# Attention loop: four score banks, relocated value and square-sum PSUM banks; early load of the first output-projection weight quarter into the gain/bias rows

A Trainium2 kernel in raw Bass, reviewed for correctness before it was run.

## The reference

~~~python
import math
import jax, jax.numpy as jnp
from jax import lax
import numpy as np
D_MODEL = 1024
BATCH = 1
SEQ = 512
DEPTH = 1
DEC_BATCH = 1
DEC_SEQ = 512
PAST_LEN = 128
HEAD_DIM = 64
N_HEADS = 8
N_KV_HEADS = 2
GROUP = N_HEADS // N_KV_HEADS
WINDOW = 128
BLOCK = 128
NUM_BUCKETS = 32
MAX_DISTANCE = 128
F_GROUPS = 4
F_CH = 128
ATTN_W = N_HEADS * HEAD_DIM
FOUR_W = F_GROUPS * F_CH
MIX_W = ATTN_W + FOUR_W
Q_COLS = ATTN_W
KV_COLS = N_KV_HEADS * HEAD_DIM
IN_COLS = Q_COLS + 2 * KV_COLS + FOUR_W
D_FF = 2816
CONV_W = 3
EPS = 1e-5
ALPHA = (2.0 * DEPTH) ** 0.25
BETA = (8.0 * DEPTH) ** -0.25
kernel_name = "hybrid_swa_fnet_convffn_encoder"
def layer_norm(x, g, b):
    xf = x.astype(jnp.float32)
    mu = jnp.mean(xf, axis=-1, keepdims=True)
    var = jnp.mean(jnp.square(xf - mu), axis=-1, keepdims=True)
    y = (xf - mu) * lax.rsqrt(var + EPS) * g.astype(jnp.float32) + b.astype(jnp.float32)
    return y.astype(x.dtype)
def rms_norm(x, g):
    xf = x.astype(jnp.float32)
    y = xf * lax.rsqrt(jnp.mean(jnp.square(xf), axis=-1, keepdims=True) + EPS) * g.astype(jnp.float32)
    return y.astype(x.dtype)
def t5_bucket(rel):
    nb = NUM_BUCKETS // 2
    ret = jnp.where(rel > 0, nb, 0)
    n = jnp.abs(rel)
    max_exact = nb // 2
    nf = jnp.maximum(n, 1).astype(jnp.float32)
    large = max_exact + (jnp.log(nf / max_exact) / math.log(MAX_DISTANCE / max_exact)
                         * (nb - max_exact)).astype(jnp.int32)
    large = jnp.minimum(large, nb - 1)
    return ret + jnp.where(n < max_exact, n, large)
def windowed_gqa(q, k, v, rel_table, sink):
    B, S, H, hd = q.shape
    nblk = S // BLOCK
    nkeys = 3 * BLOCK
    pad = ((0, 0), (BLOCK, BLOCK), (0, 0), (0, 0))
    kp = jnp.pad(k, pad)
    vp = jnp.pad(v, pad)
    qb = q.reshape(B, nblk, BLOCK, N_KV_HEADS, GROUP, hd).transpose(1, 0, 2, 3, 4, 5)
    band_rel = (jnp.arange(nkeys, dtype=jnp.int32)[None, :] - BLOCK) - jnp.arange(BLOCK, dtype=jnp.int32)[:, None]
    in_window = jnp.abs(band_rel) <= WINDOW
    bias = rel_table[t5_bucket(band_rel)].astype(jnp.float32)
    bias = bias.transpose(2, 0, 1).reshape(N_KV_HEADS, GROUP, BLOCK, nkeys)
    sink_f = sink.astype(jnp.float32).reshape(N_KV_HEADS, GROUP, 1)
    scale = HEAD_DIM ** -0.5
    def one_block(args):
        q_blk, i = args
        start = i * BLOCK
        k_blk = lax.dynamic_slice_in_dim(kp, start, nkeys, axis=1)
        v_blk = lax.dynamic_slice_in_dim(vp, start, nkeys, axis=1)
        kpos = start - BLOCK + jnp.arange(nkeys, dtype=jnp.int32)
        valid = in_window & ((kpos >= 0) & (kpos < S))[None, :]
        logits = jnp.einsum('bqkgd,bjkd->bkgqj', q_blk, k_blk,
                            preferred_element_type=jnp.float32) * scale + bias
        logits = jnp.where(valid, logits, -jnp.inf)
        m = jnp.maximum(jnp.max(logits, axis=-1), sink_f)
        p = jnp.exp(logits - m[..., None])
        denom = jnp.sum(p, axis=-1) + jnp.exp(sink_f - m)
        probs = p / denom[..., None]
        out = jnp.einsum('bkgqj,bjkd->bqkgd', probs, v_blk.astype(jnp.float32))
        return out.astype(q.dtype)
    out = lax.map(one_block, (qb, jnp.arange(nblk, dtype=jnp.int32)))
    return out.transpose(1, 0, 2, 3, 4, 5).reshape(B, S, H * hd)
def fourier_mix(u, w_f):
    B, S, _ = u.shape
    ug = u.reshape(B, S, F_GROUPS, F_CH).astype(jnp.float32)
    z = jnp.fft.fftn(ug, axes=(1, 3), norm="ortho").real
    y = jnp.einsum('bsgc,gcd->bsgd', z, w_f.astype(jnp.float32))
    return y.reshape(B, S, FOUR_W).astype(u.dtype)
def conv_ffn(x, w_up, conv_w, conv_b, w_down):
    h = x @ w_up
    C = h.shape[-1]
    h = lax.conv_general_dilated(h, conv_w.reshape(CONV_W, 1, C).astype(h.dtype),
                                 window_strides=(1,), padding='SAME',
                                 dimension_numbers=('NWC', 'WIO', 'NWC'),
                                 feature_group_count=C) + conv_b
    a, u = jnp.split(h, 2, axis=-1)
    return (jax.nn.gelu(a, approximate=False) * u) @ w_down
def encoder_layer(x, rel_table, w_in, sink, w_f, g_attn, g_four, w_o,
                  ln1_g, ln1_b, w_up, conv_w, conv_b, w_down, ln2_g, ln2_b):
    B, S, _ = x.shape
    h = x @ w_in
    q, k, v, f = jnp.split(h, [Q_COLS, Q_COLS + KV_COLS, Q_COLS + 2 * KV_COLS], axis=-1)
    q = q.reshape(B, S, N_HEADS, HEAD_DIM)
    k = k.reshape(B, S, N_KV_HEADS, HEAD_DIM)
    v = v.reshape(B, S, N_KV_HEADS, HEAD_DIM)
    attn = windowed_gqa(q, k, v, rel_table, sink)
    four = fourier_mix(f, w_f)
    mix = jnp.concatenate([rms_norm(attn, g_attn), rms_norm(four, g_four)], axis=-1) @ w_o
    x = layer_norm(ALPHA * x + mix, ln1_g, ln1_b)
    x = layer_norm(ALPHA * x + conv_ffn(x, w_up, conv_w, conv_b, w_down), ln2_g, ln2_b)
    return x
def encode(x, ln_in_g, ln_in_b, rel_table, w_in, attn_sink, w_fourier, g_attn, g_fourier,
           w_o, ln1_g, ln1_b, w_up, conv_w, conv_b, w_down, ln2_g, ln2_b):
    x = layer_norm(x, ln_in_g, ln_in_b)
    for l in range(DEPTH):
        x = encoder_layer(x, rel_table, w_in[l], attn_sink[l], w_fourier[l], g_attn[l], g_fourier[l],
                          w_o[l], ln1_g[l], ln1_b[l], w_up[l], conv_w[l], conv_b[l], w_down[l],
                          ln2_g[l], ln2_b[l])
    return x
def setup_inputs(seed: int = 0) -> dict:
    key = jax.random.key(seed)
    ks = jax.random.split(key, 24)
    f32 = jnp.float32
    nrm = lambda k, shape, s: jax.random.normal(k, shape, f32) * s
    w_qk = nrm(ks[2], (DEPTH, D_MODEL, Q_COLS + KV_COLS), D_MODEL ** -0.5)
    w_v = nrm(ks[3], (DEPTH, D_MODEL, KV_COLS), BETA * D_MODEL ** -0.5)
    w_fin = nrm(ks[4], (DEPTH, D_MODEL, FOUR_W), D_MODEL ** -0.5)
    return {
        "x_prompt": nrm(ks[0], (BATCH, SEQ, D_MODEL), 1.0),
        "x_sample": nrm(ks[1], (DEC_BATCH, DEC_SEQ, D_MODEL), 1.0),
        "ln_in_g": 1.0 + nrm(ks[5], (D_MODEL,), 0.05),
        "ln_in_b": nrm(ks[6], (D_MODEL,), 0.02),
        "rel_table": nrm(ks[7], (NUM_BUCKETS, N_HEADS), 0.5),
        "w_in": jnp.concatenate([w_qk, w_v, w_fin], axis=-1),
        "attn_sink": nrm(ks[8], (DEPTH, N_HEADS), 0.5),
        "w_fourier": nrm(ks[9], (DEPTH, F_GROUPS, F_CH, F_CH), BETA * F_CH ** -0.5),
        "g_attn": 1.0 + nrm(ks[10], (DEPTH, ATTN_W), 0.05),
        "g_fourier": 1.0 + nrm(ks[11], (DEPTH, FOUR_W), 0.05),
        "w_o": nrm(ks[12], (DEPTH, MIX_W, D_MODEL), BETA * MIX_W ** -0.5),
        "ln1_g": 1.0 + nrm(ks[13], (DEPTH, D_MODEL), 0.05),
        "ln1_b": nrm(ks[14], (DEPTH, D_MODEL), 0.02),
        "w_up": nrm(ks[15], (DEPTH, D_MODEL, 2 * D_FF), D_MODEL ** -0.5),
        "conv_w": nrm(ks[16], (DEPTH, CONV_W, 2 * D_FF), CONV_W ** -0.5),
        "conv_b": nrm(ks[17], (DEPTH, 2 * D_FF), 0.02),
        "w_down": nrm(ks[18], (DEPTH, D_FF, D_MODEL), BETA * D_FF ** -0.5),
        "ln2_g": 1.0 + nrm(ks[19], (DEPTH, D_MODEL), 0.05),
        "ln2_b": nrm(ks[20], (DEPTH, D_MODEL), 0.02),
    }
def reference(x_prompt, x_sample, ln_in_g, ln_in_b, rel_table, w_in, attn_sink, w_fourier,
              g_attn, g_fourier, w_o, ln1_g, ln1_b, w_up, conv_w, conv_b, w_down, ln2_g, ln2_b):
    y_prompt = encode(x_prompt, ln_in_g, ln_in_b, rel_table, w_in, attn_sink, w_fourier, g_attn,
                      g_fourier, w_o, ln1_g, ln1_b, w_up, conv_w, conv_b, w_down, ln2_g, ln2_b)
    y_sample = encode(x_sample, ln_in_g, ln_in_b, rel_table, w_in, attn_sink, w_fourier, g_attn,
                      g_fourier, w_o, ln1_g, ln1_b, w_up, conv_w, conv_b, w_down, ln2_g, ln2_b)
    return (y_prompt, y_sample)
_drawn_inputs = setup_inputs
def setup_inputs(seed=0):
    import zlib
    import numpy as np
    out = dict(_drawn_inputs(seed))
    spreads = {}
    factors = {'attn_sink': 27.461,
     'g_attn': 3.241,
     'g_fourier': 3.343,
     'ln1_b': 2.73,
     'conv_b': 6.542,
     'ln2_b': 2.95}
    for name, (base, spread) in spreads.items():
        noise = np.random.default_rng([zlib.crc32(name.encode()), seed]).standard_normal(out[name].shape)
        drawn = base * np.exp(spread * noise) if base else spread * noise
        out[name] = __import__('jax').numpy.asarray(drawn.astype(out[name].dtype))
    for name, factor in factors.items():
        out[name] = (out[name] * factor).astype(out[name].dtype)
    return out
~~~

## The kernel before

This version passed the check below.

Parts that the change does not touch are left out, as marked.

~~~python
import math
from contextlib import ExitStack, contextmanager
import numpy as np
import concourse.bass as bass
from concourse import mybir
F32 = mybir.dt.float32
F32R = mybir.dt.float32r
ALU = mybir.AluOpType
ACT = mybir.ActivationFunctionType
P = 128
D = 1024
SEQ = 512
NSEQ = 2
KT = D // P
TT = NSEQ * SEQ // P
TB = SEQ // P
HD = 64
HEADS = 8
KV = 2
GRP = HEADS // KV
ATTN_W = HEADS * HD
FG = 4
BUCKETS = 32
WINDOW = 128
D_FF = 2816
FT = D_FF // P
CHUNK = 2
CHUNKS = FT // CHUNK
EPS = 1e-5
ALPHA = 2.0 ** 0.25
QK_SCALE = HD ** -0.5
NEG = -1e30
RELS = 512
WO_Q = 256
PAIRS = 5
K_TILE, V_TILE = 8, 9
ORDER = (0, 2, 1, 3)
V_LNIN_G, V_LNIN_B, V_LN1_G, V_LN1_B, V_GMIX = 0, 8, 16, 24, 32
class Chain:
    def __init__(self, eng, sem):
        self.eng, self.sem, self.base, self.k = eng, sem, 0, 0
    def mark(self, ins):
        ins.then_inc(self.sem, 1)
        self.k += 1
    def settle(self):
        self.eng.wait_ge(self.sem, self.base + self.k)
    @contextmanager
    def loop(self, i, start, count, per):
# ... lines 49 to 52 left out
        self.base, self.k = first + count * per, 0
def key_blocks(blk):
    return [kb for kb in (blk - 1, blk, blk + 1) if 0 <= kb < TB]
def pt_before(u):
    return sum(len(key_blocks(v // KV)) for v in range(u))
def build(nc, x_prompt, x_sample, ln_in_g, ln_in_b, rel_table, w_in, attn_sink, w_fourier, g_attn,
          g_fourier, w_o, ln1_g, ln1_b, w_up, conv_w, conv_b, w_down, ln2_g, ln2_b,
          dft_pos, dft_ch, onehot, identity, y_prompt, y_sample):
    base = (nc.sbuf_base + 31) // 32 * 32
    top = {"at": 0}
    def at(name, shape, dt, off):
        return nc.alloc_sbuf_tensor_at(name, shape, dt, offset=base + off)
    def keep(name, shape, dt=F32):
        t = at(name, shape, dt, top["at"])
        top["at"] += (4 * int(np.prod(shape[1:])) + 31) // 32 * 32
        return t
    acc = keep("acc", [P, TT, D])
    gain_bc = keep("gain_bc", [P, D])
    bias_bc = keep("bias_bc", [P, D])
    ident = keep("ident", [P, P])
    vec = keep("vec", [P, 40])
    taps = keep("taps", [P, 2, 88])
    bn = keep("bn", [P, 2, 2, 6])
    mv = keep("mv", [P, TT, 2])
    ve = keep("ve", [P, TT])
    rstd = keep("rstd", [P, TT])
    nmr = keep("nmr", [P, TT])
    half_neg = keep("half_neg", [P, TT])
    sink8 = keep("sink8", [P, HEADS])
    m8 = keep("m8", [P, 2, GRP])
# ... lines 83 to 94 left out
    R = top["at"]
# ... lines 96 to 133 left out
    qk_lo_t = at("qk_lo_t", [P, 5, SEQ], F32R, W0 + 10240)
    vz_hi_t = at("vz_hi_t", [P, TB, 256], F32R, W0 + 20480)
    vz_lo_t = at("vz_lo_t", [P, TB, 256], F32R, W0 + 24576)
    prob = at("prob", [P, 2, GRP, 3 * P], F32, W0 + 28672)
    pT_hi = at("pT_hi", [P, 3, GRP * P], F32R, W0 + 40960)
    pT_lo = at("pT_lo", [P, 3, GRP * P], F32R, W0 + 47104)
    sq = at("sq", [P, GRP * P], F32, W0 + 53248)
    vstage = at("vstage", [P, SEQ], F32, W0 + 55296)
    mix_hi = at("mix_hi", [P, 8, NSEQ, SEQ], F32R, R + 65536)
    mix_lo = at("mix_lo", [P, 8, NSEQ, SEQ], F32R, R + 98304)
    wo_hi_t = [at("wo_hi0", [P, 8, WO_Q], F32R, R + 32768), at("wo_hi1", [P, 8, WO_Q], F32R, R + 131072)]
    wo_lo_t = [at("wo_lo0", [P, 8, WO_Q], F32R, R + 40960), at("wo_lo1", [P, 8, WO_Q], F32R, R + 139264)]
    wo_raw = at("wo_raw", [P, 8, WO_Q], F32, R + 147456)
    yE = at("yE", [P, 2, SEQ], F32, R + 155648)
    up_raw = [at("up_raw0", [P, KT, 2, P], F32, R + 159744), at("up_raw1", [P, KT, 2, P], F32, R + 65536)]
    up_hi_t = [at(f"up_hi{u}", [P, KT, 2, P], F32R, R + 73728 + 16384 * u) for u in range(2)]
    up_lo_t = [at(f"up_lo{u}", [P, KT, 2, P], F32R, R + 81920 + 16384 * u) for u in range(2)]
    dn_raw = at("dn_raw", [P, CHUNK, D], F32, R + 106496)
    dn_hi_t = at("dn_hi_t", [P, CHUNK, D], F32R, R + 114688)
    dn_lo_t = at("dn_lo_t", [P, CHUNK, D], F32R, R + 122880)
    g_hi_t = at("g_hi_t", [P, CHUNK, NSEQ * SEQ], F32R, R + 131072)
    g_lo_t = at("g_lo_t", [P, CHUNK, NSEQ * SEQ], F32R, R + 139264)
    hc = at("hc", [P, 2, NSEQ, SEQ], F32, R + 147456)
    rel_dram = nc.dram_tensor("rel_scratch", [HEADS, P, RELS], F32)
    with ExitStack() as ctx:
        ps = ctx.enter_context(nc.psum_tensor("ps", [P, 8, 512], F32))
        def sem(name):
            return ctx.enter_context(nc.semaphore(name))
        x_in = [sem(f"x_in{t}") for t in range(TT)]
        (ident_in, rows_in, const_in, gb_in, win_in, wo_in, dn_in, rel_out, bias_in, y_out) = [
            sem(n) for n in ("ident_in", "rows_in", "const_in", "gb_in", "win_in", "wo_in", "dn_in",
                             "rel_out", "bias_in", "y_out")]
        up_in = [sem("up_in0"), sem("up_in1")]
        dve_waited, act_waited = sem("dve_waited"), sem("act_waited")
        (dve_chain, halfneg_set, tab_set, var_ready, rstd_ready, norm_ready, rows_ps, vec_ready, xT_ps,
         y_ready, xT_split, win_hi_done, win_lo_done, proj_ps, proj_out, setup_hi, setup_lo,
         setup_ps, ab_hi_done, ab_lo_done, rel_ready, sink_ready, x0_ready, gb_scaled) = [sem(n) for n in (
            "dve_chain", "halfneg_set", "tab_set", "var_ready", "rstd_ready", "norm_ready", "rows_ps",
            "vec_ready", "xT_ps", "y_ready", "xT_split", "win_hi_done", "win_lo_done",
            "proj_ps", "proj_out", "setup_hi", "setup_lo", "setup_ps", "ab_hi_done", "ab_lo_done",
            "rel_ready", "sink_ready", "x0_ready", "gb_scaled")]
        (x32_ready, x_hi, x_lo, ch_ps, uv_hi, uv_lo, pq_ready, uv32_ready, y_ps, ssf_ready, vf_ready,
         rf_ready, y32_ready, yT_ps, yT_out) = [sem(n) for n in (
# ... lines 177 to 200 left out
        def _(sp):
            for t in range(TB):
                sp.dma_start(acc[:, t, :], x_tiles[t]).then_inc(x_in[t], 16)
            for n in range(2):
                sp.dma_start(win_raw[:, :, n, :], win_v[:, :, ATTN_W + n * P:ATTN_W + (n + 1) * P]).then_inc(win_in, 32)
            for t in range(TB, TT):
                sp.dma_start(acc[:, t, :], x_tiles[t]).then_inc(x_in[t], 16)
            with sp.Fori(0, 2) as i:
                sp.wait_ge(win_lo_done, 4 + i * 4)
                for tile in range(2):
                    for kv in range(KV):
                        sp.dma_start(win_raw[:, :, tile, kv * HD:(kv + 1) * HD],
                                     win_v[:, :, bass.ds(i * P + kv * GRP * HD + tile * HD, HD)]).then_inc(win_in, 16)
            with sp.Fori(0, 2) as i:
                sp.wait_ge(win_lo_done, 12 + i * 4)
                for tile in range(2):
                    sp.dma_start(win_raw[:, :, tile, :],
                                 win_v[:, :, bass.ds(i * 256 + ATTN_W + 256 + tile * P, P)]).then_inc(win_in, 32)
            sp.wait_ge(x0_ready, TT)
            sp.dma_start(gain_bc[:], ln1_g.partition_broadcast(P)).then_inc(gb_in, 16)
            sp.dma_start(bias_bc[:], ln1_b.partition_broadcast(P)).then_inc(gb_in, 16)
            sp.wait_ge(ra_ready, NSEQ)
            sp.wait_ge(o_out, NSEQ * TB)
            sp.wait_ge(pv_done, NSEQ * 2 * TB)
            for n in range(4):
                if n:
                    sp.wait_ge(wo_lo, 8 * n)
                cols = slice(n * WO_Q, (n + 1) * WO_Q)
                for kv in range(KV):
                    rows = w_o[0, kv * 256:(kv + 1) * 256, cols].rearrange("(j d) n -> d j n", d=HD)
                    sp.dma_start(wo_raw[kv * HD:(kv + 1) * HD, 0:4, :], rows).then_inc(wo_in, 16)
                sp.dma_start(wo_raw[:, 4:8, :], w_o[0, ATTN_W:D, cols].rearrange("(g d) n -> d g n", d=P)).then_inc(wo_in, 16)
            def load_up(c, u):
                for part in range(2):
                    col = c * (CHUNK * P) + part * D_FF + u * P
                    cs = slice(col, col + P) if isinstance(col, int) else bass.ds(col, P)
                    sp.dma_start(up_raw[u][:, :, part, :], up_v[:, :, cs]).then_inc(up_in[u], 16)
            def load_dn(c):
                rows = slice(c * CHUNK, (c + 1) * CHUNK) if isinstance(c, int) else bass.ds(c * CHUNK, CHUNK)
                sp.dma_start(dn_raw[:], dn_v[:, rows, :]).then_inc(dn_in, 16)
            load_up(0, 0)
            sp.wait_ge(d_ps, 16 * 4)
            load_up(0, 1)
            load_dn(0)
# ... lines 245 to 258 left out
            sp.wait_ge(x0_ready, 2 * TT)
            sp.dma_start(gain_bc[:], ln2_g.partition_broadcast(P)).then_inc(gb_in, 16)
            sp.dma_start(bias_bc[:], ln2_b.partition_broadcast(P)).then_inc(gb_in, 16)
            for t in range(TT):
                sp.wait_ge(y_ready2, t + 1)
                sp.dma_start(y_tiles[t], acc[:, t, :]).then_inc(y_out, 16)
            sp.wait_ge(y_out, 16 * TT)
        @block.gpsimd
        def _(pool):
            pool.memset(half_neg[:], -0.5).then_inc(halfneg_set, 1)
            pool.memset(ones[:], 1.0).then_inc(halfneg_set, 1)
            pool.wait_ge(halfneg_set, 2)
            def ln_rstd(t, done):
                pool.wait_ge(var_ready, done + t + 1)
                pool.tensor_tensor(rstd[:, t:t + 1], ve[:, t:t + 1], half_neg[:, 0:1], ALU.pow).then_inc(rstd_ready, 1)
            def scale_vectors(n):
                pool.wait_ge(gb_in, 32 * (n + 1))
                pool.tensor_scalar(gain_bc[:], gain_bc[:], ALPHA, None, ALU.mult).then_inc(gb_scaled, 1)
                pool.tensor_scalar(bias_bc[:], bias_bc[:], ALPHA, None, ALU.mult).then_inc(gb_scaled, 1)
                pool.wait_ge(gb_scaled, 2 * (n + 1) + n * TT)
            def residual(n, t, transposed):
                pool.wait_ge(transposed, KT * (t // TB + 1))
                pool.tensor_tensor(acc[:, t, :], acc[:, t, :], gain_bc[:], ALU.mult).then_inc(gb_scaled, 1)
                pool.wait_ge(gb_scaled, 2 * (n + 1) + n * TT + t + 1)
                pool.tensor_tensor(acc[:, t, :], acc[:, t, :], bias_bc[:], ALU.add).then_inc(x0_ready, 1)
            for t in range(TT):
                ln_rstd(t, 0)
            scale_vectors(0)
            for t in range(TT):
                residual(0, t, xT_ps)
            with pool.Fori(0, NSEQ) as b:
                for e in range(4):
                    pool.wait_ge(vf_ready, b * 4 + e + 1)
                    pool.tensor_tensor(rf[:, e:e + 1], vf[:, e:e + 1], half_neg[:, 0:1], ALU.pow).then_inc(rf_ready, 1)
                pool.wait_ge(uv_lo, b * 4 + 4)
                pool.tensor_copy(vstage[:], proj[:, V_TILE, bass.ds(b * SEQ, SEQ)]).then_inc(vst_ready, 1)
                pool.memset(f32(vz_hi_t[:, :, 64:192]), 0.0).then_inc(vz_zero, 1)
                pool.memset(f32(vz_lo_t[:, :, 64:192]), 0.0).then_inc(vz_zero, 1)
                pool.wait_ge(va_ready, b + 1)
                pool.tensor_tensor(ra[:, bass.ds(b * TB, TB)], va[:], half_neg[:, 0:TB], ALU.pow).then_inc(ra_ready, 1)
            scale_vectors(1)
            for t in range(TT):
                ln_rstd(t, TT)
            for t in range(TT):
                residual(1, t, x1T_ps)
            for t in range(TT):
                ln_rstd(t, 2 * TT)
                pool.wait_ge(y_gain, t + 1)
                pool.wait_ge(gb_in, 96)
                pool.tensor_tensor(acc[:, t, :], acc[:, t, :], bias_bc[:], ALU.add).then_inc(y_ready2, 1)
        @block.tensor
        def _(pe):
            def mm3(out, whi, wlo, xhi, xlo, start, stop):
                pe.matmul(out, whi, xhi, start=start, stop=False)
                pe.matmul(out, whi, xlo, start=False, stop=False)
                return pe.matmul(out, wlo, xhi, start=False, stop=stop)
            def transpose_features(b, norm_base, ps_sem, split_sem):
                pe.wait_ge(norm_ready, norm_base + (b + 1) * TB)
                for k in range(KT):
# ... lines 318 to 322 left out
                    last.then_inc(ps_sem, 1)
            def project(bank, tile, b, lo_count, split_count):
                for k in range(KT):
                    if k % 4 == 0:
# ... lines 327 to 332 left out
                return last
            pe.wait_ge(ident_in, 16)
            pe.wait_ge(rows_in, 16 * 11)
            pe.transpose(ps[:, 4, 0:40], vec_rows[:], ident[0:40, 0:40])
            for r in range(2):
# ... lines 338 to 351 left out
            pe.wait_ge(xT_split, 2 * KT)
            pe.wait_ge(const_in, 16 * 6)
            pe.wait_ge(tab_set, 1)
            pe.matmul(ps[0:HEADS, 6, :], tab[:], hot[:], start=True, stop=True).then_inc(setup_ps, 1)
# ... lines 356 to 362 left out
            with pe.Fori(0, NSEQ) as b:
# ... lines 364 to 395 left out
                positions(1)
                channel(3)
                turn(0)
                positions(2)
                turn(1)
                positions(3)
                turn(2)
                turn(3)
                pe.wait_ge(vst_ready, b + 1)
                for kb in range(TB):
                    last = pe.transpose(ps[:, 2, kb * P:(kb + 1) * P], vstage[:, kb * P:(kb + 1) * P], ident[:])
                last.then_inc(v_ps, 1)
                def scores(u):
                    blk, kv = divmod(u, KV)
                    kbs = key_blocks(blk)
                    keys = slice(kbs[0] * P, (kbs[-1] + 1) * P)
                    rows = slice(kv * HD, (kv + 1) * HD)
                    for j in range(GRP):
                        n = u * GRP + j
                        if u == 0:
                            pe.wait_ge(qk_lo, b * 5 + j + 2)
                        if n >= 2:
                            pe.wait_ge(logit_done, b * 32 + n - 1)
                        out = ps[:, n % 2, 0:len(kbs) * P]
                        mm3(out, qk_hi_t[rows, j, blk * P:(blk + 1) * P], qk_lo_t[rows, j, blk * P:(blk + 1) * P],
                            qk_hi_t[rows, 4, keys], qk_lo_t[rows, 4, keys], True, True).then_inc(s_ps, 1)
                def turn_probs(u):
                    blk = u // KV
                    pe.wait_ge(p_ready, b * 32 + u * GRP + GRP)
                    if u == 0:
                        pe.wait_ge(yT_out, b * 4 + 4)
                        pe.wait_ge(y32_ready, b * 4 + 4)
                    else:
                        pe.wait_ge(pt_lo, b * pt_before(8) + pt_before(u))
                    for i in range(len(key_blocks(blk))):
                        for j in range(GRP):
                            last = pe.transpose(ps[:, 4 + i, j * P:(j + 1) * P], prob[:, u % 2, j, i * P:(i + 1) * P], ident[:])
                        last.then_inc(pt_ps, 1)
                def weigh_values(u):
                    blk, kv = divmod(u, KV)
                    kbs = key_blocks(blk)
                    bank = 7 if blk % 2 == 0 else 3
                    if u == 0:
                        pe.wait_ge(vz_lo, b * 2 + 2)
                        pe.wait_ge(vz_zero, b * 2 + 2)
                    if kv == 0 and blk >= 2:
                        pe.wait_ge(o_out, b * TB + blk - 1)
                    for i, kb in enumerate(kbs):
                        pe.wait_ge(pt_lo, b * pt_before(8) + pt_before(u) + i + 1)
                        last = mm3(ps[:, bank, :], vz_hi_t[:, kb, kv * P:(kv + 1) * P], vz_lo_t[:, kb, kv * P:(kv + 1) * P],
                                   pT_hi[:, i, :], pT_lo[:, i, :], kv == 0 and i == 0, kv == 1 and i == len(kbs) - 1)
                    last.then_inc(pv_done, 1)
                def square_sums(blk):
                    pe.wait_ge(o_out, b * TB + blk + 1)
                    for j in range(GRP):
                        last = pe.matmul(ps[:, 2, blk:blk + 1], sq[:, j * P:(j + 1) * P], ones[:], start=j == 0, stop=j == GRP - 1)
                    last.then_inc(ss_done, 1)
                scores(0)
                scores(1)
                for u in range(8):
                    turn_probs(u)
                    if u + 2 < 8:
                        scores(u + 2)
                    if u % 2 == 0 and u:
                        square_sums(u // 2 - 1)
                    weigh_values(u)
                square_sums(3)
            with pe.Fori(0, 2) as i:
                for slot in range(2):
                    for t in range(TT):
                        if t == 0:
                            pe.wait_ge(va_ready, NSEQ)
                        pe.wait_ge(d_free, i * 16 + slot * 8 + t + 1)
                        for part in range(2):
                            out = ps[:, (2 * t + part) % 8, 0:WO_Q]
                            for k in range(4 * part, 4 * part + 4):
# ... lines 472 to 479 left out
            def up(c, u, first):
                for b in range(NSEQ):
                    for part in range(2):
                        bank = 2 * b + part
                        if not first:
                            pe.wait_ge(conv_done, c * 8 + u * 4 - 3 + bank)
                        for k in range(KT):
                            if k % 4 == 0:
# ... lines 488 to 525 left out
        def _(dve):
# ... lines 527 to 529 left out
            def ln_stats(t):
# ... lines 531 to 534 left out
                chain.settle()
                dve.tensor_scalar(ve[:, t:t + 1], mv[:, t, 1:2], EPS, None, ALU.add).then_inc(var_ready, 1)
            def ln_norm(t, n):
                dve.wait_ge(rstd_ready, n * TT + t + 1)
                dve.tensor_scalar(acc[:, t, :], acc[:, t, :], mv[:, t, 0:1], rstd[:, t:t + 1],
                                  ALU.subtract, ALU.mult).then_inc(norm_ready, 1)
            def split_features(b, y, y_sem, split_sem):
                for k in range(KT):
# ... lines 543 to 571 left out
            lo_part(trig_lo[:], trig_raw[:], trig_hi[:], setup_lo)
            dve.tensor_scalar(sink8[:], sink8[:], 1.0 / QK_SCALE, None, ALU.mult).then_inc(sink_ready, 1)
            dve.wait_ge(ab_hi_done, 1)
            lo_part(ab_lo[:].rearrange("p g c d -> p c g d"), ps[:, 4:6, :].rearrange("p c (g d) -> p c g d", g=FG),
# ... lines 576 to 579 left out
            with dve.Fori(0, NSEQ) as b, chain.loop(b, 0, NSEQ, 1 + 2 * 8):
# ... lines 581 to 585 left out
                chain.settle()
                dve.tensor_tensor(X32[:, 0], t32[:, :, 0, :], t32[:, :, 1, :], ALU.add).then_inc(x32_ready, 1)
                dve.tensor_tensor(X32[:, 1], t32[:, :, 0, :], t32[:, :, 1, :], ALU.subtract).then_inc(x32_ready, 1)
                for s in range(4):
# ... lines 590 to 593 left out
                def scale_rows(e):
                    dve.wait_ge(ssf_ready, b * 4 + e + 1)
                    dve.tensor_scalar(vf[:, e:e + 1], ssf[:, e:e + 1], 1.0 / (FG * P), EPS, ALU.mult, ALU.add).then_inc(vf_ready, 1)
                    dve.wait_ge(rf_ready, b * 4 + e + 1)
                    if e >= 2:
                        dve.wait_ge(yT_ps, b * 4 + e - 1)
                    dve.tensor_scalar(y32[:, e % 2].rearrange("p g d -> p (g d)"), ps[:, 4 + e % 2, :], rf[:, e:e + 1], None, ALU.mult).then_inc(y32_ready, 1)
                for e in range(2):
                    dve.wait_ge(uv_hi, b * 4 + e + 1)
# ... lines 603 to 611 left out
                dve.tensor_tensor(uv32[:, 0], pa, qb, ALU.subtract)
                dve.tensor_tensor(uv32[:, 1], pb, qa, ALU.add).then_inc(uv32_ready, 1)
                dve.tensor_tensor(uv32[:, 2], pa, qb, ALU.add)
                dve.tensor_tensor(uv32[:, 3], qa, pb, ALU.subtract).then_inc(uv32_ready, 1)
# ... lines 616 to 628 left out
                    lo_part(vz_lo_t[:, :, cols], vps[:, :, kv * HD:(kv + 1) * HD], vz_hi_t[:, :, cols], vz_lo)
                def logits(u):
                    blk, kv = divmod(u, KV)
                    kbs = key_blocks(blk)
                    width = len(kbs) * P
                    first = (kbs[0] - blk + 1) * P
                    if u >= 2:
                        dve.wait_ge(pt_ps, b * pt_before(8) + pt_before(u - 1))
                    for j in range(GRP):
                        h = kv * GRP + j
                        dve.wait_ge(s_ps, b * 32 + u * GRP + j + 1)
                        dve.sem_inc(dve_waited, 1)
                        dve.tensor_tensor_reduce(prob[:, u % 2, j, 0:width], ps[:, (u * GRP + j) % 2, 0:width],
                                                 bias8[:, h, first:first + width], 1.0, sink8[:, h:h + 1],
                                                 ALU.add, ALU.max, m8[:, u % 2, j:j + 1]).then_inc(logit_done, 1)
                    dve.wait_ge(logit_done, b * 32 + (u + 1) * GRP)
                    dve.tensor_scalar(negm[:, u % 2, :], m8[:, u % 2, :], -QK_SCALE, None, ALU.mult).then_inc(nm_ready, 1)
                    dve.tensor_tensor(sinkd[:, u % 2, :], sink8[:, kv * GRP:(kv + 1) * GRP], m8[:, u % 2, :], ALU.subtract).then_inc(nm_ready, 1)
                def normalise(u):
                    width = len(key_blocks(u // KV)) * P
                    dve.wait_ge(exp_done, b * 40 + (u + 1) * 5)
                    chain.mark(dve.tensor_tensor(den[:, u % 2, :], rowsum[:, u % 2, :], sinke[:, u % 2, :], ALU.add))
                    chain.settle()
                    chain.mark(dve.reciprocal(rden[:, u % 2, :], den[:, u % 2, :]))
                    chain.settle()
                    for j in range(GRP):
                        dve.tensor_scalar(prob[:, u % 2, j, 0:width], prob[:, u % 2, j, 0:width], rden[:, u % 2, j:j + 1],
                                          None, ALU.mult).then_inc(p_ready, 1)
                dve.wait_ge(bias_in, 16 * HEADS)
                dve.wait_ge(sink_ready, 1)
                logits(0)
                logits(1)
                normalise(0)
                for u in range(8):
                    if u + 1 < 8:
                        normalise(u + 1)
                    for i in range(len(key_blocks(u // KV))):
                        dve.wait_ge(pt_hi, b * pt_before(8) + pt_before(u) + i + 1)
                        lo_part(pT_lo[:, i, :], ps[:, 4 + i, :], pT_hi[:, i, :], pt_lo)
                    if u + 2 < 8:
                        logits(u + 2)
                dve.wait_ge(ss_done, b * TB + TB)
                dve.tensor_scalar(va[:], ps[:, 2, 0:TB], 1.0 / ATTN_W, EPS, ALU.mult, ALU.add).then_inc(va_ready, 1)
            def split_wo(n):
                for k in range(8):
                    dve.wait_ge(wo_hi, n * 8 + k + 1)
                    dve.scalar_tensor_tensor(out=wo_lo_t[n % 2][:, k, :], in0=wo_raw[:, k, :], scalar=vec[:, V_GMIX + k:V_GMIX + k + 1],
                                             in1=f32(wo_hi_t[n % 2][:, k, :]), op0=ALU.mult, op1=ALU.subtract).then_inc(wo_lo, 1)
            def split_mix(b):
                for k in range(8):
                    dve.wait_ge(mix_hi_done, b * 8 + k + 1)
                    lo_part(mix_lo[:, k, b, :], mix32[:, k, b, :], mix_hi[:, k, b, :], mix_lo_done)
            split_mix(0)
            split_wo(0)
            split_mix(1)
            dve.wait_ge(ra_ready, NSEQ)
            dve.wait_ge(x0_ready, TT)
            dve.sem_inc(d_free, 4)
            for n in range(4):
                for t in range(TT):
# ... lines 689 to 694 left out
                    chain.settle()
                    dve.tensor_tensor(acc[:, t, cols], ps[:, (2 * t + 1) % 8, 0:WO_Q], acc[:, t, cols], ALU.add).then_inc(d_free, 1)
                    if n == 3:
                        dve.wait_ge(d_free, 4 + n * 8 + t + 1)
# ... lines 699 to 711 left out
            def conv(c, u, b):
# ... lines 713 to 720 left out
                for part in range(2):
                    w = bass.ds(col + part * FT, 1) if not isinstance(col, int) else slice(col + part * FT, col + part * FT + 1)
                    dve.scalar_tensor_tensor(out=hc[:, part, b, 0:SEQ - 1], in0=ps[:, 2 * b + part, 1:SEQ], scalar=taps[:, 1, w],
                                             in1=hc[:, part, b, 0:SEQ - 1], op0=ALU.mult, op1=ALU.add).then_inc(conv_done, 1)
            def gate(c, u, b):
                n = c * 4 + u * 2 + b
                dve.wait_ge(gelu_done, n + 1)
                dve.tensor_tensor(hc[:, 0, b, :], hc[:, 0, b, :], hc[:, 1, b, :], ALU.mult).then_inc(g_ready, 1)
                dve.wait_ge(g_hi, n + 1)
                lo_part(g_lo_t[:, u, b * SEQ:(b + 1) * SEQ], hc[:, 0, b, :], g_hi_t[:, u, b * SEQ:(b + 1) * SEQ], g_lo)
            def add_down(c, t, half):
                dve.wait_ge(dn_ps, c * 16 + 2 * t + half + 1)
                cols = slice(half * 512, (half + 1) * 512)
                dve.tensor_tensor(acc[:, t, cols], ps[:, 4 + (2 * t + half) % 4, :], acc[:, t, cols], ALU.add).then_inc(dn_free, 1)
            def chunk(c, with_down, with_next):
                if with_down:
# ... lines 737 to 762 left out
            def gain(t):
                dve.wait_ge(y_norm, t + 1)
                dve.wait_ge(gb_in, 96)
                dve.tensor_tensor(acc[:, t, :], acc[:, t, :], gain_bc[:], ALU.mult).then_inc(y_gain, 1)
            for t in range(TT):
                for half in range(2):
# ... lines 769 to 774 left out
                dve.scalar_tensor_tensor(out=nmr[:, t:t + 1], in0=mv[:, t, 0:1], scalar=-1.0, in1=rstd[:, t:t + 1],
                                         op0=ALU.mult, op1=ALU.mult).then_inc(norm_ready, 1)
            gain(TT - 1)
        @block.scalar
        def _(act):
            def copy(out, in_, done=None, amount=1):
                ins = act.activation(out, in_, ACT.Copy)
                if done is not None:
                    ins.then_inc(done, amount)
                return ins
            act.dma_start(ident[:], identity).then_inc(ident_in, 16)
            row = 0
            for src in (ln_in_g, ln_in_b, ln1_g[0], ln1_b[0]):
# ... lines 788 to 813 left out
            def affine_features(b, y, vg, vb, ps_sem, y_sem, split_sem):
                for k in range(KT):
# ... lines 816 to 819 left out
                    act.activation(y[:, k % 2, :], ps[:, 6 + k % 2, :], ACT.Identity, bias=vec[:, vb + k:vb + k + 1],
                                   scale=vec[:, vg + k:vg + k + 1]).then_inc(y_sem, 1)
            def project_out(place, bank, b, count):
                act.wait_ge(proj_ps, count)
                copy(proj[:, place, b * SEQ:(b + 1) * SEQ], ps[:, bank, :], proj_out)
            act.wait_ge(win_in, 64)
            split_win(0, 0)
            split_win(0, 1)
            affine_features(0, yA, V_LNIN_G, V_LNIN_B, xT_ps, y_ready, xT_split)
            affine_features(1, yA, V_LNIN_G, V_LNIN_B, xT_ps, y_ready, xT_split)
            act.wait_ge(const_in, 16 * 6)
            copy(ch_hi[:], ch_raw[:], setup_hi)
            copy(wf_hi[:], wf_raw[:], setup_hi)
# ... lines 833 to 836 left out
            project_out(V_TILE, 3, 1, 4)
            act.wait_ge(win_in, 128)
            split_win(1, 0)
            split_win(1, 1)
            act.wait_ge(setup_ps, 1)
            copy(ab_hi[:].rearrange("p g c d -> p c g d"), ps[:, 4:6, :].rearrange("p c (g d) -> p c g d", g=FG), ab_hi_done)
            act.wait_ge(setup_ps, 2)
            act.activation(rel8[:], ps[0:HEADS, 6, :], ACT.Copy, scale=1.0 / QK_SCALE).then_inc(rel_ready, 1)
            act.wait_ge(rel_ready, 1)
            act.dma_start(rel_dram[:], rel8[:].unsqueeze(1).to_broadcast([HEADS, P, RELS])).then_inc(rel_out, 16)
            act.wait_ge(rel_out, 16)
            for h in range(HEADS):
                act.dma_start(bias8[:, h, :], bass.AP(rel_dram, h * P * RELS + P - 1, [[RELS - 1, P], [1, 3 * P]])).then_inc(bias_in, 16)
            act.wait_ge(setup_lo, 3)
            with act.Fori(1, PAIRS - 1) as n:
                for tile in range(2):
# ... lines 853 to 856 left out
                    if tile == 0:
                        act.wait_ge(win_in, n * 64 + 128)
                    split_win(0, tile)
            for tile in range(2):
                for b in range(NSEQ):
                    project_out(6 + tile, 2 * tile + b, b, 4 * (PAIRS - 1) + 2 * tile + b + 1)
            with act.Fori(0, NSEQ) as b:
# ... lines 864 to 868 left out
                def squares(e):
                    if e:
                        act.wait_ge(ssf_ready, b * 4 + e)
                    act.wait_ge(y_ps, b * 4 + e + 1)
                    act.activation(sq[:], ps[:, 4 + e % 2, :], ACT.Square, accum_out=ssf[:, e:e + 1]).then_inc(ssf_ready, 1)
                def turned(e):
                    act.wait_ge(yT_ps, b * 4 + e + 1)
# ... lines 876 to 909 left out
                def exps(u):
                    width = len(key_blocks(u // KV)) * P
                    act.wait_ge(nm_ready, b * 16 + 2 * u + 2)
                    for j in range(GRP):
                        act.activation(prob[:, u % 2, j, 0:width], prob[:, u % 2, j, 0:width], ACT.Exp,
                                       bias=negm[:, u % 2, j:j + 1], scale=QK_SCALE,
                                       accum_out=rowsum[:, u % 2, j:j + 1]).then_inc(exp_done, 1)
                    act.activation(sinke[:, u % 2, :], sinkd[:, u % 2, :], ACT.Exp, scale=QK_SCALE).then_inc(exp_done, 1)
                exps(0)
                exps(1)
                for u in range(8):
                    blk = u // KV
                    for i in range(len(key_blocks(blk))):
                        act.wait_ge(pt_ps, b * pt_before(8) + pt_before(u) + i + 1)
                        if i == 0 and u:
                            act.wait_ge(pv_done, b * 8 + u)
                        copy(pT_hi[:, i, :], ps[:, 4 + i, :], pt_hi)
                    if u + 2 < 8:
                        exps(u + 2)
                    if u % 2 == 1:
                        act.wait_ge(pv_done, b * 8 + u + 1)
                        act.sem_inc(act_waited, 1)
                        bank = 7 if blk % 2 == 0 else 3
                        dst = mix32[:, 0:4, bass.ds(b, 1), blk * P:(blk + 1) * P].rearrange("p j o q -> p j (o q)")
                        copy(dst, ps[:, bank, :].rearrange("p (j q) -> p j q", j=GRP))
                        if blk:
                            act.wait_ge(ss_done, b * TB + blk)
                        act.activation(sq[:], ps[:, bank, :], ACT.Square).then_inc(o_out, 1)
            def split_wo(n):
                act.wait_ge(wo_in, 48 * (n + 1))
                if n >= 2:
                    act.wait_ge(d_ps, 16 * (n - 1))
                for k in range(8):
                    act.activation(wo_hi_t[n % 2][:, k, :], wo_raw[:, k, :], ACT.Copy, scale=vec[:, V_GMIX + k:V_GMIX + k + 1]).then_inc(wo_hi, 1)
            def split_mix(b):
                for k in range(8):
                    copy(mix_hi[:, k, b, :], mix32[:, k, b, :], mix_hi_done)
            act.wait_ge(o_out, NSEQ * TB)
            act.wait_ge(yT_out, NSEQ * 4)
            act.wait_ge(ra_ready, NSEQ)
            act.wait_ge(va_ready, NSEQ)
            split_mix(0)
            split_wo(0)
            split_mix(1)
            for n in range(1, 4):
                split_wo(n)
            def split_up(c, u, slot_count=None):
                act.wait_ge(up_in[u], c * 32 + 32)
                if slot_count is not None:
# ... lines 959 to 962 left out
            def split_dn(c, first):
                act.wait_ge(dn_in, c * 16 + 16)
                if not first:
                    act.wait_ge(dn_ps, c * 16)
                for f in range(CHUNK):
                    copy(dn_hi_t[:, f, :], dn_raw[:, f, :], dn_hi)
            def centre(c, u, b, first):
                col = c * CHUNK + u
                for part in range(2):
# ... lines 972 to 978 left out
                    act.activation(hc[:, part, b, :], ps[:, 2 * b + part, :], ACT.Identity, bias=taps[:, 1, w1],
                                   scale=taps[:, 0, w1]).then_inc(hc_ready, 1)
            def gelu(c, u, b):
                act.wait_ge(conv_done, c * 8 + u * 4 + b * 2 + 2)
# ... lines 983 to 1014 left out
            for t in range(TT):
                act.wait_ge(norm_ready, 2 * TT + t + 1)
                act.activation(acc[:, t, :], acc[:, t, :], ACT.Identity, bias=nmr[:, t:t + 1], scale=rstd[:, t:t + 1]).then_inc(y_norm, 1)
def position_dft():
    r = np.arange(P)[:, None, None]
# ... lines 1020 to 1036 left out
_INS = ["x_prompt", "x_sample", "ln_in_g", "ln_in_b", "rel_table", "w_in", "attn_sink", "w_fourier", "g_attn",
        "g_fourier", "w_o", "ln1_g", "ln1_b", "w_up", "conv_w", "conv_b", "w_down", "ln2_g", "ln2_b"]
def kernel(**inputs):
# ... lines 1040 to 1047 left out
    args = [nc.dram_tensor(name, a.shape, mybir.dt.from_np(a.dtype), kind="ExternalInput").ap() for name, a in arrays.items()]
    outs = [nc.dram_tensor(name, (1, SEQ, D), F32, kind="ExternalOutput").ap() for name in ("out_prompt", "out_sample")]
# ... lines 1050 to 1053 left out
~~~

## The change

The change lets the tensor engine run up to four heads of scores ahead of the vector engine, by giving each head of a group its own PSUM bank (0 to 3). To free those banks, weighted values always accumulate in bank 7, and the per-block square sums move to four spare columns at the end of bank 3. It also fetches the first quarter of `w_o` during the attention loop, into the SBUF rows of `gain_bc` and `bias_bc`, which are idle between the first residual and layer norm 1. The layer-norm-1 gain and bias are loaded after the last weight quarter, and the pool engine scales them after computing the reciprocal standard deviations.

~~~diff
--- before.py
+++ after.py
@@ -66,8 +66,9 @@
         t = at(name, shape, dt, top["at"])
         top["at"] += (4 * int(np.prod(shape[1:])) + 31) // 32 * 32
         return t
     acc = keep("acc", [P, TT, D])
+    GB = top["at"]
     gain_bc = keep("gain_bc", [P, D])
     bias_bc = keep("bias_bc", [P, D])
     ident = keep("ident", [P, P])
     vec = keep("vec", [P, 40])
@@ -142,9 +143,9 @@
     mix_hi = at("mix_hi", [P, 8, NSEQ, SEQ], F32R, R + 65536)
     mix_lo = at("mix_lo", [P, 8, NSEQ, SEQ], F32R, R + 98304)
     wo_hi_t = [at("wo_hi0", [P, 8, WO_Q], F32R, R + 32768), at("wo_hi1", [P, 8, WO_Q], F32R, R + 131072)]
     wo_lo_t = [at("wo_lo0", [P, 8, WO_Q], F32R, R + 40960), at("wo_lo1", [P, 8, WO_Q], F32R, R + 139264)]
-    wo_raw = at("wo_raw", [P, 8, WO_Q], F32, R + 147456)
+    wo_raw_t = [at("wo_raw_first", [P, 8, WO_Q], F32, GB)] + 3 * [at("wo_raw", [P, 8, WO_Q], F32, R + 147456)]
     yE = at("yE", [P, 2, SEQ], F32, R + 155648)
     up_raw = [at("up_raw0", [P, KT, 2, P], F32, R + 159744), at("up_raw1", [P, KT, 2, P], F32, R + 65536)]
     up_hi_t = [at(f"up_hi{u}", [P, KT, 2, P], F32R, R + 73728 + 16384 * u) for u in range(2)]
     up_lo_t = [at(f"up_lo{u}", [P, KT, 2, P], F32R, R + 81920 + 16384 * u) for u in range(2)]
@@ -159,10 +160,10 @@
         ps = ctx.enter_context(nc.psum_tensor("ps", [P, 8, 512], F32))
         def sem(name):
             return ctx.enter_context(nc.semaphore(name))
         x_in = [sem(f"x_in{t}") for t in range(TT)]
-        (ident_in, rows_in, const_in, gb_in, win_in, wo_in, dn_in, rel_out, bias_in, y_out) = [
-            sem(n) for n in ("ident_in", "rows_in", "const_in", "gb_in", "win_in", "wo_in", "dn_in",
+        (ident_in, rows_in, const_in, gb_in, win_in, wo_first_in, wo_in, dn_in, rel_out, bias_in, y_out) = [
+            sem(n) for n in ("ident_in", "rows_in", "const_in", "gb_in", "win_in", "wo_first_in", "wo_in", "dn_in",
                              "rel_out", "bias_in", "y_out")]
         up_in = [sem("up_in0"), sem("up_in1")]
         dve_waited, act_waited = sem("dve_waited"), sem("act_waited")
         (dve_chain, halfneg_set, tab_set, var_ready, rstd_ready, norm_ready, rows_ps, vec_ready, xT_ps,
@@ -216,21 +217,23 @@
                 for tile in range(2):
                     sp.dma_start(win_raw[:, :, tile, :],
                                  win_v[:, :, bass.ds(i * 256 + ATTN_W + 256 + tile * P, P)]).then_inc(win_in, 32)
             sp.wait_ge(x0_ready, TT)
-            sp.dma_start(gain_bc[:], ln1_g.partition_broadcast(P)).then_inc(gb_in, 16)
-            sp.dma_start(bias_bc[:], ln1_b.partition_broadcast(P)).then_inc(gb_in, 16)
-            sp.wait_ge(ra_ready, NSEQ)
-            sp.wait_ge(o_out, NSEQ * TB)
-            sp.wait_ge(pv_done, NSEQ * 2 * TB)
             for n in range(4):
-                if n:
+                if n == 1:
+                    sp.wait_ge(ra_ready, NSEQ)
+                    sp.wait_ge(o_out, NSEQ * TB)
+                    sp.wait_ge(pv_done, NSEQ * 2 * TB)
+                elif n:
                     sp.wait_ge(wo_lo, 8 * n)
+                wo_raw, arrived = wo_raw_t[n], wo_in if n else wo_first_in
                 cols = slice(n * WO_Q, (n + 1) * WO_Q)
                 for kv in range(KV):
                     rows = w_o[0, kv * 256:(kv + 1) * 256, cols].rearrange("(j d) n -> d j n", d=HD)
-                    sp.dma_start(wo_raw[kv * HD:(kv + 1) * HD, 0:4, :], rows).then_inc(wo_in, 16)
-                sp.dma_start(wo_raw[:, 4:8, :], w_o[0, ATTN_W:D, cols].rearrange("(g d) n -> d g n", d=P)).then_inc(wo_in, 16)
+                    sp.dma_start(wo_raw[kv * HD:(kv + 1) * HD, 0:4, :], rows).then_inc(arrived, 16)
+                sp.dma_start(wo_raw[:, 4:8, :], w_o[0, ATTN_W:D, cols].rearrange("(g d) n -> d g n", d=P)).then_inc(arrived, 16)
+            sp.dma_start(gain_bc[:], ln1_g.partition_broadcast(P)).then_inc(gb_in, 16)
+            sp.dma_start(bias_bc[:], ln1_b.partition_broadcast(P)).then_inc(gb_in, 16)
             def load_up(c, u):
                 for part in range(2):
                     col = c * (CHUNK * P) + part * D_FF + u * P
                     cs = slice(col, col + P) if isinstance(col, int) else bass.ds(col, P)
@@ -295,11 +298,11 @@
                 pool.memset(f32(vz_hi_t[:, :, 64:192]), 0.0).then_inc(vz_zero, 1)
                 pool.memset(f32(vz_lo_t[:, :, 64:192]), 0.0).then_inc(vz_zero, 1)
                 pool.wait_ge(va_ready, b + 1)
                 pool.tensor_tensor(ra[:, bass.ds(b * TB, TB)], va[:], half_neg[:, 0:TB], ALU.pow).then_inc(ra_ready, 1)
-            scale_vectors(1)
             for t in range(TT):
                 ln_rstd(t, TT)
+            scale_vectors(1)
             for t in range(TT):
                 residual(1, t, x1T_ps)
             for t in range(TT):
                 ln_rstd(t, 2 * TT)
@@ -404,20 +407,24 @@
                 pe.wait_ge(vst_ready, b + 1)
                 for kb in range(TB):
                     last = pe.transpose(ps[:, 2, kb * P:(kb + 1) * P], vstage[:, kb * P:(kb + 1) * P], ident[:])
                 last.then_inc(v_ps, 1)
-                def scores(u):
+                def scores(u, summed=None):
                     blk, kv = divmod(u, KV)
                     kbs = key_blocks(blk)
                     keys = slice(kbs[0] * P, (kbs[-1] + 1) * P)
                     rows = slice(kv * HD, (kv + 1) * HD)
                     for j in range(GRP):
                         n = u * GRP + j
                         if u == 0:
                             pe.wait_ge(qk_lo, b * 5 + j + 2)
-                        if n >= 2:
-                            pe.wait_ge(logit_done, b * 32 + n - 1)
-                        out = ps[:, n % 2, 0:len(kbs) * P]
+                        if n >= 4:
+                            pe.wait_ge(logit_done, b * 32 + n - 3)
+                        elif n == 2:
+                            pe.wait_ge(vz_lo, b * 2 + 2)
+                        if j == GRP - 1 and summed is not None:
+                            square_sums(summed)
+                        out = ps[:, j, 0:len(kbs) * P]
                         mm3(out, qk_hi_t[rows, j, blk * P:(blk + 1) * P], qk_lo_t[rows, j, blk * P:(blk + 1) * P],
                             qk_hi_t[rows, 4, keys], qk_lo_t[rows, 4, keys], True, True).then_inc(s_ps, 1)
                 def turn_probs(u):
                     blk = u // KV
@@ -433,31 +440,32 @@
                         last.then_inc(pt_ps, 1)
                 def weigh_values(u):
                     blk, kv = divmod(u, KV)
                     kbs = key_blocks(blk)
-                    bank = 7 if blk % 2 == 0 else 3
+                    bank = 7
                     if u == 0:
                         pe.wait_ge(vz_lo, b * 2 + 2)
                         pe.wait_ge(vz_zero, b * 2 + 2)
-                    if kv == 0 and blk >= 2:
-                        pe.wait_ge(o_out, b * TB + blk - 1)
+                    if kv == 0 and blk >= 1:
+                        pe.wait_ge(o_out, b * TB + blk)
                     for i, kb in enumerate(kbs):
                         pe.wait_ge(pt_lo, b * pt_before(8) + pt_before(u) + i + 1)
                         last = mm3(ps[:, bank, :], vz_hi_t[:, kb, kv * P:(kv + 1) * P], vz_lo_t[:, kb, kv * P:(kv + 1) * P],
                                    pT_hi[:, i, :], pT_lo[:, i, :], kv == 0 and i == 0, kv == 1 and i == len(kbs) - 1)
                     last.then_inc(pv_done, 1)
                 def square_sums(blk):
                     pe.wait_ge(o_out, b * TB + blk + 1)
                     for j in range(GRP):
-                        last = pe.matmul(ps[:, 2, blk:blk + 1], sq[:, j * P:(j + 1) * P], ones[:], start=j == 0, stop=j == GRP - 1)
+                        last = pe.matmul(ps[:, 3, 3 * P + blk:3 * P + blk + 1], sq[:, j * P:(j + 1) * P], ones[:], start=j == 0, stop=j == GRP - 1)
                     last.then_inc(ss_done, 1)
                 scores(0)
                 scores(1)
                 for u in range(8):
                     turn_probs(u)
                     if u + 2 < 8:
-                        scores(u + 2)
-                    if u % 2 == 0 and u:
+                        scores(u + 2, u // 2 - 1 if u % 2 == 0 and u else None)
+                    elif u % 2 == 0:
+                        pe.wait_ge(logit_done, b * 32 + 32)
                         square_sums(u // 2 - 1)
                     weigh_values(u)
                 square_sums(3)
             with pe.Fori(0, 2) as i:
@@ -637,9 +645,9 @@
                     for j in range(GRP):
                         h = kv * GRP + j
                         dve.wait_ge(s_ps, b * 32 + u * GRP + j + 1)
                         dve.sem_inc(dve_waited, 1)
-                        dve.tensor_tensor_reduce(prob[:, u % 2, j, 0:width], ps[:, (u * GRP + j) % 2, 0:width],
+                        dve.tensor_tensor_reduce(prob[:, u % 2, j, 0:width], ps[:, j, 0:width],
                                                  bias8[:, h, first:first + width], 1.0, sink8[:, h:h + 1],
                                                  ALU.add, ALU.max, m8[:, u % 2, j:j + 1]).then_inc(logit_done, 1)
                     dve.wait_ge(logit_done, b * 32 + (u + 1) * GRP)
                     dve.tensor_scalar(negm[:, u % 2, :], m8[:, u % 2, :], -QK_SCALE, None, ALU.mult).then_inc(nm_ready, 1)
@@ -667,13 +675,13 @@
                         lo_part(pT_lo[:, i, :], ps[:, 4 + i, :], pT_hi[:, i, :], pt_lo)
                     if u + 2 < 8:
                         logits(u + 2)
                 dve.wait_ge(ss_done, b * TB + TB)
-                dve.tensor_scalar(va[:], ps[:, 2, 0:TB], 1.0 / ATTN_W, EPS, ALU.mult, ALU.add).then_inc(va_ready, 1)
+                dve.tensor_scalar(va[:], ps[:, 3, 3 * P:3 * P + TB], 1.0 / ATTN_W, EPS, ALU.mult, ALU.add).then_inc(va_ready, 1)
             def split_wo(n):
                 for k in range(8):
                     dve.wait_ge(wo_hi, n * 8 + k + 1)
-                    dve.scalar_tensor_tensor(out=wo_lo_t[n % 2][:, k, :], in0=wo_raw[:, k, :], scalar=vec[:, V_GMIX + k:V_GMIX + k + 1],
+                    dve.scalar_tensor_tensor(out=wo_lo_t[n % 2][:, k, :], in0=wo_raw_t[n][:, k, :], scalar=vec[:, V_GMIX + k:V_GMIX + k + 1],
                                              in1=f32(wo_hi_t[n % 2][:, k, :]), op0=ALU.mult, op1=ALU.subtract).then_inc(wo_lo, 1)
             def split_mix(b):
                 for k in range(8):
                     dve.wait_ge(mix_hi_done, b * 8 + k + 1)
@@ -928,20 +936,23 @@
                         exps(u + 2)
                     if u % 2 == 1:
                         act.wait_ge(pv_done, b * 8 + u + 1)
                         act.sem_inc(act_waited, 1)
-                        bank = 7 if blk % 2 == 0 else 3
+                        bank = 7
                         dst = mix32[:, 0:4, bass.ds(b, 1), blk * P:(blk + 1) * P].rearrange("p j o q -> p j (o q)")
                         copy(dst, ps[:, bank, :].rearrange("p (j q) -> p j q", j=GRP))
                         if blk:
                             act.wait_ge(ss_done, b * TB + blk)
                         act.activation(sq[:], ps[:, bank, :], ACT.Square).then_inc(o_out, 1)
             def split_wo(n):
-                act.wait_ge(wo_in, 48 * (n + 1))
+                if n:
+                    act.wait_ge(wo_in, 48 * n)
+                else:
+                    act.wait_ge(wo_first_in, 48)
                 if n >= 2:
                     act.wait_ge(d_ps, 16 * (n - 1))
                 for k in range(8):
-                    act.activation(wo_hi_t[n % 2][:, k, :], wo_raw[:, k, :], ACT.Copy, scale=vec[:, V_GMIX + k:V_GMIX + k + 1]).then_inc(wo_hi, 1)
+                    act.activation(wo_hi_t[n % 2][:, k, :], wo_raw_t[n][:, k, :], ACT.Copy, scale=vec[:, V_GMIX + k:V_GMIX + k + 1]).then_inc(wo_hi, 1)
             def split_mix(b):
                 for k in range(8):
                     copy(mix_hi[:, k, b, :], mix32[:, k, b, :], mix_hi_done)
             act.wait_ge(o_out, NSEQ * TB)
~~~

## The check

The check is the build for the chip, then a run in the instruction-level simulator with its race detector on. The run must end, and the outputs must be finite and agree with the reference within bounds. The ways it can end:

A. it passes
B. a data race: two accesses to the same memory (SBUF, PSUM or DRAM) that nothing orders, a PSUM bank conflict among them
C. a semaphore race: a wait that different increments can meet, or an increment or clear that is not ordered with a wait and can change what the wait sees
D. deadlock or hang: instructions wait on each other for ever, whether the build finds the cycle, the simulator stops, or the run times out
E. NaN or inf turns up in an output or on the way
F. wrong values: finite, but they differ from the reference by more than the check allows
G. a read of memory that was never written or still holds another tile's data, or an access out of bounds
H. the build refuses the kernel: no space, an operand or instruction that the hardware rules do not allow, or a check of the builder such as low-precision accumulation
I. the chip stops the program with an error

## The review, before the run

**Bank 3, shared by head-3 scores and square sums (least trusted).**
- Columns: scores span at most 3 key blocks, columns 0–383. Sums use 384–387, so they are disjoint.
- Bank collision with VectorE: in `scores(4, 0)` at j=3, n=19, PE first waits `logit_done >= b*32+16`. That covers n=15, the previous bank-3 read. Only then does it call `square_sums(0)`.
- In `scores(6, 1)`, n=27 waits for 24, which covers n=23. At u=6 PE waits `b*32 + 32`. `square_sums(3)` follows that wait.
- Written bits: each sum group opens and closes before the next bank-3 group. A later `start=True` clears bits, not data (the Trainium skill's PSUM page). The old bank-2 sums already survived such clears.
- The `va` read waits `ss_done >= b*TB+TB`. After the loop, PE waits `va_ready >= NSEQ` before any projection bank.
- At trip 1, PE's Fourier writes must follow trip 0's `va` read. The PE lines are left out, but those matmuls consume `x_lo`, which VectorE produces in trip 1 after `va`. Bank 2 needed the same protection before.

**Bank 3 at n=3 of u=0.** Its own wait is the `qk_lo` one; PE has also just passed the n=2 wait `vz_lo >= b*2+2` and, earlier, `vst_ready`. Pool gives `vst_ready` after `uv_lo >= b*4+4`, past the channel-bank reads.

**Bank 2.** ScalarE and then VectorE read the value transposes. `vz_lo >= b*2+2` covers both before n=2 overwrites the bank. Those producers precede `logits(0)` and `exps(0)` in their own streams, so the earlier wait closes no cycle.

**Bank 7.** `weigh_values` for blk≥1 waits `o_out >= b*TB+blk`, the increment on the Square that follows the copy. Blk 3's reads finish before trip 1, because `square_sums(3)` waits `o_out >= b*TB+4`. Probability transposes use only banks 4–6.

**Deadlock in the loop.**
- `scores(4, 0)` needs `o_out` of blk 0. ScalarE gives it at u=1 after `exps(3)` and `pv_done` 2, all fed by PE work at u≤1.
- `scores(6, 1)` needs blk 1's `o_out`, whose `ss_done` 1 came in `scores(4, 0)`.
- At u=6, `logits(7)` itself waits for `scores(7)` and `turn_probs(5)`, both issued at u=5, and VectorE's work before it is fed by PE work at u≤5. Blk 2's `o_out` needs `ss_done` 2, already given.

**Early weight load.**
- `GB` spans gain and bias contiguously: 4096 + 4096 = 8192 bytes, exactly 8×256×4.
- SP waits `x0_ready >= TT`. Each bias add follows a pool wait on its gain multiply, so both buffers are idle.
- The separate `wo_first_in` reaches 48 from its three DMAs. `wo_in` reaches 48, 96 and 144 for n=1, 2, 3, matching `48 * n`.
- n=2 is issued only after `wo_lo >= 16`, so its increments cannot satisfy n=1's wait.
- `wo_raw` is first written at n=1, behind the old `ra_ready`, `o_out` and `pv_done` waits. n=2 and n=3 wait 16 and 24.
- The gain reload follows `wo_lo >= 24`, past both readers of the first quarter.

**Lost transitive ordering.** `wo_first_in` no longer implies `pv_done`. ScalarE still waits `va_ready >= NSEQ`, which follows `ss_done` 8 and hence all PE work in the loop. `ra_ready` covers pool.

**Pool order.** `ln_rstd(t, TT)` needs only `var_ready`, so VectorE's norms do not wait for the late gain load. `gb_scaled` is 10 before `scale_vectors(1)` and 12 after it, matching `2*(n+1)+n*TT`. `wo_lo` 24 does not depend on the scaled vectors, so there is no cycle.

**Shapes and numerics.** VectorE reads `ps[:, j, ...]`, matching PE's `ps[:, j, ...]`. Sum columns agree on both sides. No arithmetic changes, and the one added semaphore is modest.

The residual doubt lies in the left-out Fourier lines and their use of bank 3.

A 0.88, B 0.05, C 0.01, D 0.02, E 0.005, F 0.02, G 0.005, H 0.01, I 0.00

Forecast: A

## The result

The version passed the check.

## Which parts matter

Each of these was run through the same check:

- the change without its part at lines 441 to 459 (from `if kv == 0 and blk >= 2:`) of the kernel before: failed with a data race ("PsumBankConflict: PSUM bank conflict (core 0): DVE READ(ps) and the earlier PE WRITE(ps) both use PSUM bank 2, partitions 0-31, and nothing orders them: the earlier instruction is PE instruction #750 and engine DVE is only synchronized with PE instructions through #743. Two engines may not access one 2048-byte PSUM bank within the same 32-partition quadrant at the same time, reads included and whether or not their bytes overlap (here partitions 0-127 on PE and 0-127 on DVE): the bank is one single-ported RAM per partition and the hardware does not arbitr")

## Why

The riskiest place is the move of the square sums from bank 2 into `ps[:, 3, 3 * P + blk:3 * P + blk + 1]`. Bank 3 also takes the scores of head 3. Disjoint columns do not help here, because the simulator guards a whole bank per quadrant. Two sides need ordering.

- **Earlier VectorE read, then PE sums.** In `scores(4, 0)` at j=3, n is 19, and PE first passes `pe.wait_ge(logit_done, b * 32 + n - 3)`. That count of 16 covers n=15, the previous user of bank 3. `scores(6, 1)` does the same with n=27 and n=23.
- **PE sums, then the next VectorE read.** `square_sums(summed)` is issued before head 3's `mm3`, whose last matmul increments `s_ps`. VectorE's wait for that head therefore also covers the sums.
- **No scores left.** At u=6 PE waits `logit_done >= b * 32 + 32` before `square_sums(2)`. `square_sums(3)` comes later still. The `va` read waits `ss_done >= b * TB + TB`.

The run with a part left out bears on the second side. It restored three things together: the old wait in `weigh_values`, the sums in bank 2, and the old loop order with sums after all four heads. Bank 2 now holds head 2's scores, so VectorE read it while PE's later sums were not covered.

The message says the write is PE instruction #750 and VectorE is synchronised through #743. That distance of seven fits three matmuls of head 3 plus the four matmuls of `square_sums`, counted after head 2's last matmul and without the waits. It fits u=2 and u=4 alike, and is an inference from the code.

The sums keep their values under later scores. Each group opens with `start=j == 0` and closes before another bank-3 group opens. The Trainium skill's PSUM page says a first matmul clears written bits over the bank, not the data.

Bank 7 is now used by every block. `pe.wait_ge(o_out, b * TB + blk)` holds the next block until the Square has read the bank. The wait is also implied: `square_sums(blk - 1)` waits for the same count just before in PE order, in both loop forms. The left-out run therefore says nothing about this wait.

For the early weight load:
- SP waits `x0_ready >= TT`, after the last pool access to the gain and bias rows in the first residual.
- The two rows are 8192 bytes together, the size of `wo_raw_first`.
- The reload follows `wo_lo >= 24`, so both readers of the first quarter are done.
- `wo_first_in` is needed because n=1 no longer waits for `wo_lo`. On a shared semaphore, the arrivals of n=1 could fill the 48 meant for n=0 (not run).

Another small slip: writing `if summed:` for `summed is not None` would skip block 0 (not run). On ScalarE, the wait `ss_done >= b * TB + blk` for blk=1 stands before the Square that gives `o_out`. On PE, the `o_out` wait of `square_sums(1)` stands before its `ss_done` increment. In the first trip ScalarE would wait for PE and PE for ScalarE.

The evidence does not settle the early load or the bank-7 wait by a run of their own. The three restored pieces were not tried one by one. The Fourier lines, which may use bank 3 in the second trip, are left out; only the pass speaks for them.

## On a chip

The pass is a simulator run, and nothing shown ran on a chip or timed the new overlap. The Trainium skill's PSUM page says a bank × quadrant collision on trn2 returns wrong data and an error status, so the semaphore order carries over as a requirement. That the sums survive later scores on silicon rests on the page's measurement that only bits are cleared.

## The review in hindsight

The forecast was right, and the review named the right place: "Bank 3, shared by head-3 scores and square sums (least trusted)". It closed the earlier side by counting n=19 against 16 and n=27 against 24, then matching the u=6 wait for 32.

There is one real gap. For the sums of blocks 0 and 1, which share the bank with scores still to come, the review closed only the earlier side: "Only then does it call `square_sums(0)`." It did not say why VectorE's next read of bank 3 comes after the sums. That side is closed by the call standing before head 3's `mm3` and its `s_ps` increment. It is the side on which the run with a part left out failed.

The review also credits the `o_out` wait in `weigh_values` with guarding bank 7. That is true, but `square_sums` already imposes the same count earlier in PE order.

## What to carry to other kernels

When small results move into spare columns of a PSUM bank that another stream uses, check both sides: the reader's previous access before the write, and the write before the reader's next access. A write issued after the matmul that signals the reader is not covered by that signal, even in other columns. For the second side, check that the extra write stands ahead of a signal that the reader waits for before its next access to the bank. That signal does not cover the reader's previous access: before its write, the writer must have passed a wait that covers it, directly or through other waits.
